# A change to a kernel

A Trainium2 kernel in raw Bass. Each change is traced through the code before it is run; then its result is given, and at the end why.

## The inputs

From the reference program:

~~~python
D_MODEL = 1024
BATCH = 1
SEQ = 256
DEPTH = 2
A_HEADS = 4
A_DK = 64
A_DV = 64
B_HEADS = 8
B_GROUPS = 2
B_HPG = B_HEADS // B_GROUPS
B_DH = 64
C_HEADS = 4
C_DH = 64
MIX_WIDTH = A_HEADS * A_DV + B_HEADS * B_DH + C_HEADS * C_DH
D_FF = 4 * D_MODEL
ROPE_THETA = 500000.0
ROT_DIM = B_DH // 4
EPS = 1e-6
NEG_BIG = -1e30
POS_BIG = 1e30
TINY = 1e-30
HGRN_CHUNK = 64
CMP_BLOCK = 32
CMP_STRIDE = 16
CMP_HIDDEN = 128
SEL_BLOCK = 64
SEL_TOPK = 16
WINDOW = 512
NSA_QBLOCK = 64
FOX_QBLOCK = 128
IN_SPLIT = (
    A_HEADS * A_DK, A_HEADS * A_DK, A_HEADS * A_DV, A_HEADS * A_DV,
    B_HEADS * B_DH,
    B_GROUPS * B_DH, B_GROUPS * B_DH,
    B_GROUPS * B_DH, B_GROUPS * B_DH,
    B_GROUPS * B_DH, B_GROUPS * B_DH,
    3 * B_HEADS,
    C_HEADS * C_DH, C_HEADS * C_DH, C_HEADS * C_DH, C_HEADS,
)
IN_WIDTH = sum(IN_SPLIT)
CTX_LEN = 256
GRID_W = 64
HALF = 0.5
D_FF_2 = 2816
N_ADA = 9
CONV_CH = 384
CONV_K = 31
N_HEADS = 8
Q_LORA = 384
KV_LORA = 256
QK_NOPE = 64
def setup_inputs(seed=0):
    out = dict(first_inputs(seed))
    for name, value in second_inputs(seed + 1).items():
        if name != "x":
            out[name + "_2"] = value
    return out
def setup_inputs(seed=0):
    import zlib
    import numpy as np
    out = dict(_drawn_inputs(seed))
    spreads = {}
    factors = {'norm1_g': 2.701,
     'hgrn_lb_logits': 4.128,
     'hgrn_onorm_g': 7.458,
     'nsa_qn_g': 8.0,
     'nsa_kn_g': 8.0,
     'nsa_cmp_pos': 8.0,
     'fox_qn_g': 8.0,
     'fox_kn_g': 8.0,
     'fox_fb': 54.104,
     'ctx_2': 8.0,
     'c_ctx_2': 3.484,
     'b_ada_2': 5.036,
     'g_ffn1_2': 8.0,
     'g_mix_2': 8.0,
     'b_dw_2': 63.257,
     'ln_g_conv_2': 64.0,
     'ln_b_conv_2': 64.0,
     'b_pw_conv_2': 50.68,
     'g_qnorm_2': 8.0,
     'w_uq_2': 4.855,
     'g_kvnorm_2': 8.0,
     'b_fourier_2': 57.067,
     'b_bgate_2': 41.358,
     'g_ffn2_2': 8.0,
     'g_final_2': 7.745}
    for name, (base, spread) in spreads.items():
        noise = np.random.default_rng([zlib.crc32(name.encode()), seed]).standard_normal(out[name].shape)
        drawn = base * np.exp(spread * noise) if base else spread * noise
        out[name] = jnp.asarray(drawn.astype(out[name].dtype))
    for name, factor in factors.items():
        out[name] = (out[name] * factor).astype(out[name].dtype)
    return out
~~~

## The kernel

This version passes the check below. Parts that the changes do not touch are left out, as marked.

~~~python
from contextlib import ExitStack
import numpy as np
import concourse.bass as bass
from concourse import mybir
F32 = mybir.dt.float32
U32 = mybir.dt.uint32
F32R = mybir.dt.float32r
ALU = mybir.AluOpType
ACT = mybir.ActivationFunctionType
AX_X = mybir.AxisListType.X
P = 128
D = 1024
KT = D // P
T = 256
TT = T // P
DEPTH = 2
EPS = 1e-6
NEG_BIG = -1e30
TINY = 1e-30
DH = 64
LN_SPLIT = 2.0 ** 60
LOG_EXP = "natural_log_exp_and_others"
N_CMP = 15
CMP_L = 32
HG_CHUNK = 64
HG_LEVELS = (32, 16, 8, 4, 2, 1)
FF1 = 4 * D // P
FF2 = 22
CONV_K = 31
PAD = CONV_K // 2
TP = T + 2 * PAD
CT = 3
QH = 8
NOPE = 64
ROPE = 32
QK = NOPE + ROPE
ATTN_SCALE = float(QK) ** -0.5
G4 = 4
COL_GROUP = 32
COL_GROUPS = 4
class Product:
    def __init__(self, chunk, group, n, tiles, split, split0):
        self.chunk, self.group, self.n, self.tiles, self.cpg = chunk, group, n, tiles, len(tiles)
        self.split, self.split0 = split, split0
class Segment:
    def __init__(self, pattern, chunk, times, at):
        self.pattern, self.chunk, self.times, self.at = pattern, chunk, times, at
class Group:
    def __init__(self, m, at, i, per):
        self.m, self.at, self.i, self.per = m, at, i, per
class Unit:
    def __init__(self, kind, tt, h=0, g=0, j=0, first=False, last=False):
        self.kind, self.tt, self.h, self.g, self.j = kind, tt, h, g, j
        self.first, self.last = first, last
SLOTS = 4
SLOT_TILES = 8
def stream_plan():
    plan, chunk, group, split0 = {}, 0, 0, 0
    order = []
    for l in range(DEPTH):
        order += [("in_t", l, 18, (8,), (0,)), ("in_a", l, 7, (8,), ()), ("cmp", l, 2, (8,) * 4, ()),
                  ("ada", l, 72, (8,), ()), ("wo", l, 8, (8,), (0,)),
                  ("up", l, FF1, (8,), (0,)), ("down", l, 8, (8,) * 4, (0, 1, 2, 3))]
    for l in range(DEPTH):
        order += [("ffn1", l, FF2, (8, 8), (0, 1)), ("ffn1_out", l, 8, (8, 8, 6), (1,)),
                  ("conv_in", l, CT, (8, 8), (0, 1)), ("lat_in", l, 10, (8,), (0,)),
                  ("uq", l, QH, (3,), ()), ("uk", l, QH, (2,), ()), ("uv", l, 1, (8,), ()),
                  ("mrg_conv", l, 8, (3, 8), (1,)), ("mrg_four", l, 8, (4, 8), (1,)), ("mrg_mla", l, 8, (4, 8), (1,)),
                  ("mix_out", l, 8, (8,), ()), ("ffn2", l, FF2, (8, 8), (0, 1)),
                  ("ffn2_out", l, 8, (8, 8, 6), (1,))]
    for name, l, n, tiles, split in order:
        plan[name, l] = Product(chunk, group, n, tiles, split, split0)
        chunk += n * len(tiles)
        split0 += n * len(split)
        if name not in ("ada", "uv"):
            group += n
    return plan
PLAN = stream_plan()
def period(chunks):
    return next(n for n in range(2, 2 * SLOTS + 1, 2) if n * chunks % SLOTS == 0)
def segments():
    out, seen, pos = [], {}, 0
    for lin in PLAN.values():
        pattern = lin.tiles if len(set(lin.tiles)) > 1 else lin.tiles[:1]
        times = lin.n * lin.cpg // len(pattern)
        if out and out[-1].pattern == pattern:
            out[-1].times += times
        else:
            out.append(Segment(pattern, pos, times, dict(seen)))
        for w in pattern:
            seen[w] = seen.get(w, 0) + times
        pos += times * len(pattern)
    return out, seen
SEGMENTS, WIDTHS = segments()
CONST_ALL = [("ident", P), ("ones_d", P), ("fold", 2)]
CONST_1 = [("blk64", P), ("rot", P), ("dup", 2 * P), ("rotdup", 2 * P), ("cos", T), ("sin", T),
           ("ccos", 2 * N_CMP), ("csin", 2 * N_CMP), ("causal", P), ("cmask", TT * N_CMP),
           ("cneg", TT * N_CMP), ("own", QH), ("tri", TT * T), ("gtk", TT * T), ("reset", 2 * T), ("lvl", 8 * P)]
CONST_2 = [("ones_ct", P), ("ones_kv", P), ("rot96", P), ("dft_c", 2 * P), ("dft_t", TT * 2 * T), ("mcos", T),
           ("msin", T)]
def columns(items):
    at, out = 0, {}
    for name, n in items:
        out[name] = (at, n)
        at += n
    return out, at
CONST_SETS = [columns(c) for c in (CONST_ALL, CONST_1, CONST_2)]
# ... lines 108 to 111 left out
PARAM_ALL = [("lb", 4), ("cvec", 16), ("gfin", 8), ("bada", 72 * DEPTH)]
PARAM_SETS = [columns(PARAM_ALL), columns([(f"{n}@{l}", c) for l in range(DEPTH) for n, c in PARAM_L1]),
              columns([(f"{n}@@{l}", c) for l in range(DEPTH) for n, c in PARAM_L2])]
def shape_constants():
# ... lines 116 to 137 left out
    def rope(pos):
        ang = (pos.astype(np.float32)[None, :] * inv[:, None]).astype(np.float32)
        cs, sn = np.ones((P, len(pos))), np.zeros((P, len(pos)))
        for b in (0, 8, DH, DH + 8):
            cs[b:b + 8], sn[b:b + 8] = np.cos(ang), np.sin(ang)
        return cs, sn
    c["cos"], c["sin"] = rope(np.arange(T))
    cc, cs = rope(np.arange(N_CMP) * 16 + 31)
    c["ccos"], c["csin"] = np.tile(cc, (1, 2)), np.tile(cs, (1, 2))
# ... lines 147 to 156 left out
    c["reset"] = np.tile((np.arange(2 * T) % HG_CHUNK != 0).astype(float), (P, 1))
# ... lines 158 to 176 left out
    row, col = np.repeat(np.arange(T // 64), 64), np.tile(np.arange(64), T // 64)
# ... lines 178 to 188 left out
def chan(v):
    return v.reshape(-1, P).T
def pack_params(a):
    rows = {}
    def rep(v):
        return np.tile(v.reshape(1, -1), (P, 1))
# ... lines 195 to 199 left out
    for l in range(DEPTH):
        twice = lambda v: np.tile(v.reshape(-1, 1), (2, 1))
        qn, kn = twice(a["nsa_qn_g"][l]), twice(a["nsa_kn_g"][l])
        fq, fk = twice(a["fox_qn_g"][l]), twice(a["fox_kn_g"][l])
        r = {"norm1": chan(a["norm1_g"][l]), "norm2": chan(a["norm2_g"][l]), "onorm": twice(a["hgrn_onorm_g"][l]),
             "qkg": np.concatenate([kn, kn, qn, qn, qn, qn, fq, fq, fk, fk], 1),
             "pos": np.tile(a["nsa_cmp_pos"][l].transpose(2, 0, 1).reshape(DH, -1), (2, 1)),
# ... lines 207 to 223 left out
def tiles(w):
    k, n = w.shape
    m = -(-n // P)
    if n % P:
        w = np.concatenate([w, np.zeros((k, m * P - n), w.dtype)], 1)
    return w.reshape(k // P, P, m, P).transpose(2, 1, 0, 3)
def place(w, at):
    out = np.zeros((w.shape[0], P), w.dtype)
    out[:, at:at + w.shape[1]] = w
    return out
def pack_stream(a):
    out = {w: [] for w in WIDTHS}
    def put(t):
        t = np.ascontiguousarray(t)
        out[t.shape[1]].append(t.reshape(P, -1))
    def halves(t, w):
        for m in range(t.shape[0]):
            for c in range(0, t.shape[2], w):
                put(t[m][:, c:c + w])
    def quads(w):
        t = w.reshape(KT // 2, 2, P, -1, 4 * P).transpose(3, 0, 2, 1, 4)
        for q in range(t.shape[0]):
            for c in range(t.shape[1]):
                put(t[q, c].reshape(P, 8, P))
# ... lines 248 to 255 left out
        for which in range(2):
# ... lines 257 to 264 left out
    def pairs(x, y):
        for m in range(x.shape[0]):
            put(x[m])
            put(y[m])
# ... lines 269 to 294 left out
def channel_major(x):
    return np.ascontiguousarray(x.T.reshape(-1, P, x.shape[0]).transpose(1, 0, 2))
class Semaphores:
    def __init__(self, sem):
# ... lines 299 to 345 left out
        self.att_c = sem("att_c")
        self.att_v = sem("att_v")
        self.att_o = sem("att_o")
        self.stored = sem("stored")
        self.csilu = sem("csilu")
        self.cv_in = sem("cv_in")
        self.cv_done = sem("cv_done")
        self.ln_ms = sem("ln_ms")
        self.ln_cen = sem("ln_cen")
        self.ln_sq = sem("ln_sq")
        self.ln_rs = sem("ln_rs")
        self.ln_n = sem("ln_n")
        self.ln_out = sem("ln_out")
        self.c_sq = sem("c_sq")
        self.c_ms = sem("c_ms")
        self.c_rs = sem("c_rs")
        self.c_n = sem("c_n")
        self.q_rot = sem("q_rot")
        self.q_done = sem("q_done")
        self.kr_rot = sem("kr_rot")
        self.kr_done = sem("kr_done")
        self.v_done = sem("v_done")
        self.f_mm = sem("f_mm")
        self.f_sb = sem("f_sb")
        self.sig_g = sem("sig_g")
        self.silu = sem("silu")
        self.padded = sem("padded")
        self.final = sem("final")
        self.ada_row = sem("ada_row")
        self.ada_t = sem("ada_t")
        self.ada_out = sem("ada_out")
        self.w_hi = sem("w_hi")
        self.w_lo = sem("w_lo")
        self.lo_used = sem("lo_used")
        self.norm_value = sem("norm_value")
        self.norm_hi = sem("norm_hi")
        self.hid_hi = sem("hid_hi")
        self.hid_lo = sem("hid_lo")
        self.split_normed = sem("split_normed")
        self.consts1 = sem("consts1")
        self.mix_hi = sem("mix_hi")
        self.mix_lo = sem("mix_lo")
        self.up_v = sem("up_v")
        self.up_lo = sem("up_lo")
        self.cleared_c = sem("cleared_c")
def kernel_program(nc, streams, consts, params, x_cm, ctx_cm, out_cm, blocks=(1, 2)):
    with ExitStack() as stack:
        free = [-(-nc.sbuf_base // 32) * 32]
        def sb(name, shape, dt=F32):
            at = free[0]
            free[0] += -(-4 * int(np.prod(shape[1:])) // 32) * 32
            assert free[0] <= nc.sbuf_usable_end, name
            return nc.alloc_sbuf_tensor_at(name, shape, dt, offset=at)
        def sem(name):
            return stack.enter_context(nc.semaphore(name))
        ring = sb("ring", [P, SLOTS, SLOT_TILES * P])
        w_hi = sb("w_hi", [P, 2, SLOT_TILES * P], F32R)
        w_lo = sb("w_lo", [P, 2, SLOT_TILES * P], F32R)
        res = sb("res", [P, KT, 2 * T])
        hn_hi = sb("hn_hi", [P, KT, 2 * T], F32R)
        hn_lo = sb("hn_lo", [P, KT, 2 * T], F32R)
        hid = sb("hid", [P, FF2 * 2 * T])
        hid_at = free[0] - 4 * FF2 * 2 * T
        work_at = free[0]
        work = sb("work", [P, 14336])
        up_hi = nc.alloc_sbuf_tensor_at("up_hi", [P, FF1, T], F32R, offset=hid_at)
        up_lo = nc.alloc_sbuf_tensor_at("up_lo", [P, FF1, T], F32R, offset=work_at + 4 * 4608)
# ... lines 413 to 421 left out
        bank = [stack.enter_context(nc.psum_tensor(f"bank{b}", [P, 512], F32)) for b in range(8)]
        def carve(buffer, sizes):
            at, out = 0, []
            for n in sizes:
                out.append(buffer[:, at:at + n])
                at += n
            return out
        def const(k, name, **dims):
            at, n = CONST_SETS[k][0][name]
            v = (con0 if k == 0 else con12)[:, at:at + n]
            return v
        def param(name):
            k = 2 if "@@" in name else 1 if "@" in name else 0
            at, n = PARAM_SETS[k][0][name]
            return (par12 if k else par0)[:, at:at + n]
        limit = sum(x.n * x.cpg for x in PLAN.values()) if 2 in blocks else PLAN["ffn1", 0].chunk
        ident, ones_d = const(0, "ident"), const(0, "ones_d")
        blk64, rot = const(1, "blk64"), const(1, "rot")
# ... lines 440 to 450 left out
        HT = 2 * T
# ... lines 452 to 498 left out
        s = Semaphores(sem)
        def turns(eng, lin, tail=0):
            per = period(lin.cpg)
            first = per if lin.chunk < SLOTS else 0
            end = (lin.n - tail) // per
            if end - first // per < 2:
# ... lines 505 to 507 left out
            for m in range(first):
                yield Group(m, m, 0, per)
            with eng.Fori(first // per, end) as i:
                for j in range(per):
                    yield Group(i * per + j, j, i, per)
            for m in range(end * per, lin.n):
                yield Group(m, m, 0, per)
        def turns_behind(eng, lin):
            per = period(lin.cpg)
            end = (lin.n - 2) // per
            looped = end - 1 >= 2
            for m in range(per if looped else lin.n):
                yield Group(m, m, 0, per), (Group(m - 1, m - 1, 0, per) if m else None)
            if looped:
                with eng.Fori(1, end) as i:
                    for j in range(per):
                        yield Group(i * per + j, j, i, per), Group(i * per + (j - 1), j - 1, i, per)
                for m in range(end * per, lin.n):
                    yield Group(m, m, 0, per), Group(m - 1, m - 1, 0, per)
            yield None, Group(lin.n - 1, lin.n - 1, 0, per)
        def slot_of(lin, g, c):
            return (lin.chunk + g.at * lin.cpg + c) % SLOTS
        def turn_of(lin, g, c):
            return (lin.chunk + g.at * lin.cpg + c) // SLOTS + g.i * (g.per * lin.cpg // SLOTS)
        def wait_weights(pe, lin, g, c):
            pe.wait_ge(landed[slot_of(lin, g, c)], (turn_of(lin, g, c) + 1) * 16)
        def split_number(lin, g, j):
            return lin.split0 + g.at * len(lin.split) + j + g.i * (g.per * len(lin.split))
        def split_high(act, lin, g, j):
            n_split = len(lin.split)
            at = Group(g.m, g.at + j // n_split, g.i, g.per)
            c = lin.split[j % n_split]
            slot, number = slot_of(lin, at, c), split_number(lin, g, j)
            even = (lin.split0 + g.at * n_split + j) % 2
            wait_weights(act, lin, at, c)
            if not (isinstance(number, int) and number < 2):
                act.wait_ge(s.lo_used, number)
            w = lin.tiles[c] * P
            act.activation(w_hi[:, even, 0:w], ring[:, slot, 0:w], ACT.Copy).then_inc(s.w_hi, 1)
        def split_low(eng, lin, g, j):
            n_split = len(lin.split)
            at = Group(g.m, g.at + j // n_split, g.i, g.per)
            c = lin.split[j % n_split]
            slot = slot_of(lin, at, c)
            even = (lin.split0 + g.at * n_split + j) % 2
            number = split_number(lin, g, j)
            eng.wait_ge(s.w_hi, number + 1)
            w = lin.tiles[c] * P
            eng.tensor_tensor(w_lo[:, even, 0:w], ring[:, slot, 0:w], w_hi[:, even, 0:w].bitcast(F32),
                              ALU.subtract).then_inc(s.w_lo, 1)
        def first_split(split, eng, lin):
            split(eng, lin, Group(0, 0, 0, period(lin.cpg)), 0)
        def splits_ahead(split, eng, lin, g, following=None):
            n_split = len(lin.split)
            for j in range(1, n_split + 1):
                if not isinstance(g.m, int) or g.m * n_split + j < lin.n * n_split:
                    split(eng, lin, g, j)
            if following is not None and isinstance(g.m, int) and g.m == lin.n - 1:
                first_split(split, eng, following)
        def wait_split(pe, lin, g, c):
            pe.wait_ge(s.w_lo, split_number(lin, g, lin.split.index(c)) + 1)
        def split_product(pe, lin, g, c, dst, wait_part, x_hi, x_lo, start=True, stop=True, order=None):
            wait_split(pe, lin, g, c)
            number = lin.split0 + g.at * len(lin.split) + lin.split.index(c)
            order = order or range(lin.tiles[c])
            for k in order:
                if g.at == 0:
                    wait_part(0, k)
                mm = pe.matmul(dst, w_lo[:, number % 2, k * P:(k + 1) * P], x_hi(k),
                               start=(start and k == order[0]), stop=False)
                if k == order[0]:
                    mm.then_inc(s.lo_used, 1)
            for k in order:
                high = w_hi[:, number % 2, k * P:(k + 1) * P]
                pe.matmul(dst, high, x_hi(k), start=False, stop=False)
                if g.at == 0:
                    wait_part(1, k)
                mm = pe.matmul(dst, high, x_lo(k), start=False, stop=(stop and k == order[-1]))
            mm.then_inc(used[slot_of(lin, g, c)], 1)
        def normed_hi(w):
            return lambda k: hn_hi[:, k, 0:w]
        def normed_lo(w):
            return lambda k: hn_lo[:, k, 0:w]
        def parity(lin, g):
            return (lin.group + g.at) % 2
        def wait_banks(pe, lin, g):
            before = (lin.group + g.at) // 2 + g.i * (g.per // 2)
            if not (isinstance(before, int) and before == 0):
                pe.wait_ge(drained[parity(lin, g)], before)
        def wait_products(eng, lin, g):
            c = lin.cpg - 1
            eng.wait_ge(used[slot_of(lin, g, c)], turn_of(lin, g, c) + 1)
        def wait_drained(eng, lin, m):
            n = lin.group + m
            eng.wait_ge(drained[n % 2], n // 2 + 1)
        def wait_all_drained(eng, lin):
            for m in range(max(lin.n - 2, 0), lin.n):
                wait_drained(eng, lin, m)
        cs = conds[:, :].rearrange("p (k c) -> p k c", c=COL_GROUP)
        fold = const(0, "fold")
        ADA_QUADS = 72 // 4
        def modulation(l):
            return mods[:, l, :].rearrange("p (n k c) -> p n k c", n=9, k=8)
        def ada_bank(l, q):
            return bank[1 + 2 * ((ADA_QUADS * l + q) % 2)]
        def ada_pe(pe, l, step):
            lin = PLAN["ada", l]
            for m in range(2 * step, min(2 * step + 2, lin.n)):
                g, q, c = Group(m, m, 0, lin.n), m // 4, m % 4
                if c == 0 and ADA_QUADS * l + q >= 2:
                    pe.wait_ge(s.ada_out, ADA_QUADS * l + q - 1)
                wait_weights(pe, lin, g, 0)
# ... lines 620 to 626 left out
            q = (step - 3) // 2
            if step % 2 == 1 and 0 <= q < ADA_QUADS:
                pe.wait_ge(s.ada_row, ADA_QUADS * l + q + 1)
                for j in range(4):
# ... lines 631 to 633 left out
        def ada_act(act, l, step):
            q = (step - 2) // 2
            if step % 2 == 0 and 0 <= q < ADA_QUADS:
                lin = PLAN["ada", l]
                wait_products(act, lin, Group(4 * q + 3, 4 * q + 3, 0, lin.n))
                if ADA_QUADS * l + q >= 1:
                    act.wait_ge(s.ada_t, ADA_QUADS * l + q)
                act.activation(ada_row, ada_bank(l, q)[:, :], ACT.Copy).then_inc(s.ada_row, 1)
        def ada_dve(dve, l, step):
            q = (step - 4) // 2
            if step % 2 == 0 and 0 <= q < ADA_QUADS:
                dve.wait_ge(s.ada_t, ADA_QUADS * l + q + 1)
                c0 = 72 * l + 4 * q
                dve.tensor_tensor(mods[:, l, 8 * q:8 * q + 8].rearrange("p (m c) -> p m c", c=2),
                                  ada_bank(l, q)[:, 0:8].rearrange("p (m c) -> p m c", c=2),
                                  param("bada")[:, c0:c0 + 4].unsqueeze(2).broadcast_to([P, 4, 2]),
                                  ALU.add).then_inc(s.ada_out, 1)
        SHIFT, SCALE, GATE = (0, 3, 6), (1, 4, 7), (2, 5, 8)
        LAST_NORM = 5 * DEPTH
        OUT_LINS = [(a, l) for l in range(DEPTH) for a in ("wo", "down")] + [
            (a, l) for l in range(DEPTH) for a in ("ffn1_out", "mix_out", "ffn2_out")]
        def norm_width(n):
            return T if n < 2 * DEPTH or n >= LAST_NORM - 1 else 2 * T
        def is_split(n):
            return n < LAST_NORM
# ... lines 659 to 678 left out
        def norm_pe(pe, n):
            w = norm_width(n)
            pe.wait_ge(s.squares, KT * (n + 1))
            pe.matmul(bank[7][:, 0:w], ones_d, sumsq[:, 0:w], start=True, stop=True).then_inc(s.mean_sq, 1)
        def norm_low(dve, n, k):
            w = norm_width(n)
            dve.wait_ge(s.norm_hi, KT * n + k + 1)
            l, which = divmod(n - 2 * DEPTH, 3)
            for c in range(w // T):
                t = slice(c * T, (c + 1) * T)
                last = dve.scalar_tensor_tensor(out=hn_lo[:, k, t], in0=sq[:, k, t],
                                                scalar=modulation(l)[:, SHIFT[which], k, c:c + 1],
                                                in1=hn_hi[:, k, t].bitcast(F32), op0=ALU.add, op1=ALU.subtract)
            last.then_inc(s.split_normed, 1)
        EARLY = 6
# ... lines 694 to 717 left out
        def scores(x):
            return bank[4 + x.u % 2]
        def half_scores(x, hh):
            return bank[(4, 5, 0, 2)[2 * (x.u % 2) + hh]]
        def unit_scores(pe, x):
# ... lines 723 to 732 left out
            for hh in range(2):
                rows = slice(hh * DH, hh * DH + DH)
                dst = half_scores(x, hh)[:, 0:x.keys]
                if x.kind == "fox":
                    pe.matmul(dst, qkn[rows, 6 + x.j, q], qkn[rows, 8 + x.j, 0:x.keys], start=True, stop=False)
                else:
                    key = kd[rows, x.g, 0 if x.kind == "slc" else 1, 0:x.keys]
                    pe.matmul(dst, qr[rows, 2 * x.g + x.j, q], key, start=True, stop=False)
            for hh in range(2):
                dst = half_scores(x, hh)[:, 0:x.keys]
                if x.kind == "fox":
                    for st in range(x.kt):
                        pe.matmul(dst, fa[:, st, 2 * x.j + hh, q], gtk[:, st, 0:x.keys], start=False, stop=False)
                mm = pe.matmul(dst[:, x.keys - P:x.keys], ident, causal, start=False, stop=True)
            mm.then_inc(s.att_s, 1)
        def unit_turn(pe, x):
            pe.wait_ge(s.att_p, x.u + 1)
            if x.u >= 1:
                pe.wait_ge(s.att_c, x.u)
            if x.kind == "cmp":
                mm = pe.transpose(bank[6][0:heads_n, 0:P], pr[:, x.u % 2, 0:heads_n], ident)
            else:
                for c in range(2 * x.kt):
                    mm = pe.transpose(bank[6][:, c * P:(c + 1) * P], pr[:, x.u % 2, c * P:(c + 1) * P], ident)
            mm.then_inc(s.att_t, 1)
        VCOL = {"slc": 384, "win": 512, "fox": 640}
        def unit_values(pe, x):
            if x.kind == "cmp":
                return
            pe.wait_ge(s.att_c, x.u + 1)
            if x.first and x.o >= 1:
                pe.wait_ge(s.att_o, x.o)
            if x.kind == "slc":
                h = 4 * x.g + 2 * x.j
                pe.matmul(bank[7][:, 0:P], own_b[0:heads_n, h * DH:(h + 2) * DH], c_pt[0:heads_n, x.tt, :],
                          start=True, stop=False, skip_group_check=True)
            for k in range(x.kt):
                for hh in range(2):
                    head = 2 * x.j + hh if x.kind == "fox" else x.g
                    c0 = VCOL[x.kind] + head * DH
                    mm = pe.matmul(bank[7][hh * DH:(hh + 1) * DH, 0:P], vtok[:, k, c0:c0 + DH],
                                   pt[:, x.v % 2, (hh * x.kt + k) * P:(hh * x.kt + k + 1) * P],
                                   start=(x.kind == "fox" and k == 0), stop=(x.last and k == x.kt - 1),
                                   skip_group_check=True)
            mm.then_inc(s.att_v, 1)
        def attention_pe(pe, l, units):
            unit_scores(pe, units[0])
            for n in range(len(units) + 2):
                if n + 1 < len(units):
                    unit_scores(pe, units[n + 1])
                ada_pe(pe, l, EARLY + n)
                if 1 <= n <= len(units):
                    unit_turn(pe, units[n - 1])
                if n >= 2:
                    unit_values(pe, units[n - 2])
        def unit_max(dve, x):
# ... lines 789 to 791 left out
            if x.kind == "cmp":
                dst = c_sm[:, 0:heads_n].rearrange("p (h k) -> p h k", h=QH)
                pairs_of = c_sm[:, 0:heads_n].rearrange("p (m hh k) -> p m hh k", hh=2, k=N_CMP)
                for hh in range(2):
# ... lines 796 to 799 left out
                dve.drain()
                dve.tensor_reduce(c_max, dst, AX_X, ALU.max)
                dve.drain()
                dve.tensor_tensor(dst, dst, c_max.unsqueeze(2).broadcast_to([P, QH, N_CMP]),
                                  ALU.subtract).then_inc(s.att_m, 1)
                return
# ... lines 806 to 839 left out
        def attention_dve(dve, l, units):
            for n in range(len(units) + 2):
                if n < len(units):
                    unit_max(dve, units[n])
                ada_dve(dve, l, EARLY + n)
                if 1 <= n <= len(units):
                    unit_norm(dve, units[n - 1])
# ... lines 847 to 859 left out
        def unit_copy(act, x):
            act.wait_ge(s.att_t, x.u + 1)
            if x.kind == "cmp":
                act.activation(c_pt[0:heads_n, x.tt, :], bank[6][0:heads_n, 0:P], ACT.Copy).then_inc(s.att_c, 1)
                return
            if x.v >= 2:
                act.wait_ge(s.att_v, x.v - 1)
            n = 2 * x.kt * P
            act.activation(pt[:, x.v % 2, 0:n], bank[6][:, 0:n], ACT.Copy).then_inc(s.att_c, 1)
        def unit_out(act, x):
            if not x.last:
                return
            act.wait_ge(s.att_v, x.v + 1)
            m = 6 + x.j if x.kind == "fox" else 2 + 2 * x.g + x.j
            act.activation(mixt[:, m, x.tt * P:(x.tt + 1) * P], bank[7][:, 0:P],
                           ACT.Copy).then_inc(s.att_o, 1)
        def attention_act(act, l, units):
            for n in range(len(units) + 2):
                if n < len(units):
                    unit_exp(act, units[n])
                if 1 <= n <= len(units):
                    unit_copy(act, units[n - 1])
                if n >= 2:
                    unit_out(act, units[n - 2])
                ada_act(act, l, EARLY + n)
        NL = len(HG_LEVELS)
        HG_STEPS = NL + 3
        MIX_STEPS = EARLY + len(units_block1(0)) + 2
        MIX_ORDER = (2, 3, 4, 5, 6, 7, 0, 1)
        def hg_banks(l, n):
            u = l * HG_STEPS + n
            return u, bank[4 + 2 * (u % 2)], bank[5 + 2 * (u % 2)]
        def hg_decayed(l, n):
            return l * (HG_STEPS - 1) + (n if n < NL + 1 else n - 1)
        def hg_pe(pe, l):
# ... lines 895 to 915 left out
            for kt in range(2):
                for hh in range(2):
                    rows, c0 = slice(hh * DH, hh * DH + DH), 128 + (2 * kt + hh) * DH
                    for tt in range(TT):
                        dst = bank[4][rows, kt * T + tt * P:kt * T + (tt + 1) * P]
                        pe.matmul(dst, vtok[:, tt, c0:c0 + DH], scores_hg[:, hh, kt * 2 + tt, :],
                                  start=True, stop=(tt == 0), skip_group_check=True)
                        if tt == 1:
                            mm = pe.matmul(dst, vtok[:, 0, c0:c0 + DH], scores_far[:, hh, kt, :],
                                           start=False, stop=True, skip_group_check=True)
            mm.then_inc(s.hg_o, 1)
            pe.wait_ge(s.hg_osq, l + 1)
            pe.matmul(bank[5][:, :], blk64, ee, start=True, stop=True).then_inc(s.hg_oms, 1)
        def halves(ap, L):
            v = ap.rearrange("p (b h t) -> p b h t", h=2, t=L)
            return v[:, :, 0, :], v[:, :, 1, :]
        def hg_dve(dve, l):
# ... lines 933 to 965 left out
            for n, L in enumerate(steps):
# ... lines 967 to 981 left out
                else:
# ... lines 983 to 988 left out
                    else:
                        dve.tensor_tensor(er, gr, mid, ALU.subtract).then_inc(s.hg_g, 1)
                if n >= 1 and steps[n - 1] is not None or L == "far":
                    take(n - 1)
                dve.wait_ge(s.hg_e, hg_decayed(l, n) + 1)
                if L == "far":
                    kl, ql = [t.rearrange("p (k h t) -> p k h t", k=2, h=2)[:, :, i, :] for t, i in ((kc, 0), (q8, 1))]
                    eh = ee.rearrange("p (k h t) -> p k h t", k=2, h=2)
                    dst = qk.rearrange("p (k h t) -> p k h t", k=2, h=2)
                    el, er, dl, dr = eh[:, :, 0, :], eh[:, :, 1, :], dst[:, :, 0, :], dst[:, :, 1, :]
                else:
                    kl, ql = halves(kc, L)[0], halves(q8, L)[1]
# ... lines 1001 to 1017 left out
        def hg_act(act, l):
# ... lines 1019 to 1036 left out
            act.activation(hn_hi[:, 0:2, 0:T], mixt[:, 0:2, :], ACT.Copy).then_inc(s.mix_hi, 1)
        def input_product(pe, lin, g, c, dst, norm, w):
            def wait_part(part, k):
                if c == 0:
                    pe.wait_ge((s.norm_hi, s.split_normed)[part], KT * norm + k + 1)
            split_product(pe, lin, g, c, dst, wait_part, normed_hi(w), normed_lo(w))
        def dense_t(pe, lin, norm):
            w = norm_width(norm)
            for g in turns(pe, lin):
                wait_banks(pe, lin, g)
                input_product(pe, lin, g, 0, bank[2 * parity(lin, g)][:, 0:w], norm, w)
        def hid_split_number(lin):
            return [x for x in PLAN.values() if x.split and x.tiles == lin.tiles].index(lin)
        def hidden_product(pe, lin, g, x, w):
            last, row = sum(lin.tiles) - 1, 0
            for c in range(lin.cpg):
                if c in lin.split:
                    split_product(pe, lin, g, c, bank[2 * parity(lin, g)][:, 0:w],
                                  lambda part, k: pe.wait_ge((s.hid_hi, s.hid_lo)[part], KT * hid_split_number(lin) + k + 1),
                                  normed_hi(w), normed_lo(w), start=False, stop=False)
                    row += lin.tiles[c]
                    continue
# ... lines 1059 to 1064 left out
        def block1_pe(pe, l):
# ... lines 1066 to 1097 left out
            for g in turns(pe, lin):
                wait_banks(pe, lin, g)
                pe.wait_ge(s.blocks, 2 * l + g.m + 1)
                for c in range(4):
                    wait_weights(pe, lin, g, c)
                    for i in range(8):
                        mm = pe.matmul(bank[2 * parity(lin, g)][:, 0:2 * N_CMP],
                                       ring[:, slot_of(lin, g, c), i * P:(i + 1) * P],
                                       bc_b[:, (g.m * CMP_L + 8 * c + i) * 2 * N_CMP:(g.m * CMP_L + 8 * c + i + 1) * 2 * N_CMP],
                                       start=(c == 0 and i == 0), stop=(c == 3 and i == 7))
                    mm.then_inc(used[slot_of(lin, g, c)], 1)
            pe.wait_ge(s.rope, 4 * l + 4)
# ... lines 1110 to 1129 left out
            for g in turns(pe, lin):
                wait_banks(pe, lin, g)
                split_product(pe, lin, g, 0, bank[2 * parity(lin, g)][:, 0:T],
                              lambda part, k: pe.wait_ge((s.mix_hi, s.mix_lo)[part], 2 * l + (1 if k >= 2 else 2)),
                              normed_hi(T), normed_lo(T), order=MIX_ORDER)
            norm_pe(pe, 2 * l + 1)
            dense_t(pe, PLAN["up", l], 2 * l + 1)
# ... lines 1137 to 1144 left out
        def block1_act(act, l):
# ... lines 1146 to 1152 left out
            for g, prev in turns_behind(act, lin):
                if g is not None:
                    splits_ahead(split_high, act, lin, g)
                if prev is not None:
                    wait_products(act, lin, prev)
                    act.activation(proj[:, prev.m, :], bank[2 * parity(lin, prev)][:, 0:T],
# ... lines 1159 to 1206 left out
            for g, prev in turns_behind(act, lin):
                if g is not None:
                    splits_ahead(split_high, act, lin, g, PLAN["down", l])
                if prev is not None:
                    wait_products(act, lin, prev)
                    q = parity(lin, prev)
                    act.activation(tmp2[:, q, 0:T], bank[2 * q][:, 0:T], ACT.Relu).then_inc(drained[q], 1)
                    act.drain()
                    if not (isinstance(prev.m, int) and prev.m < 2):
                        act.wait_ge(s.up_lo, prev.m + (FF1 * l - 1))
                    act.activation(tmp3[:, q, 0:T], tmp2[:, q, 0:T], ACT.Square).then_inc(s.up_v, 1)
# ... lines 1218 to 1220 left out
        def after_down(l):
            if l < DEPTH - 1:
                return PLAN["in_t", l + 1]
            return PLAN["ffn1", 0] if 2 in blocks else None
        def norm1_dve(dve, n, gain):
            dve.wait_ge(s.rstd, n + 1)
            for k in range(KT):
                dve.scalar_tensor_tensor(out=sq[:, k, 0:T], in0=res[:, k, 0:T], scalar=gain[:, k:k + 1],
                                         in1=rstd[:, 0:T], op0=ALU.mult, op1=ALU.mult).then_inc(s.norm_value, 1)
            for k in range(KT):
                dve.wait_ge(s.norm_hi, KT * n + k + 1)
                dve.tensor_tensor(hn_lo[:, k, 0:T], sq[:, k, 0:T], hn_hi[:, k, 0:T].bitcast(F32),
                                  ALU.subtract).then_inc(s.split_normed, 1)
        def square(dve, k, c0, c1):
            dve.tensor_tensor(sq[:, 0, c0:c1], res[:, k, c0:c1], res[:, k, c0:c1], ALU.mult)
            dve.drain()
            return dve.tensor_tensor(sumsq[:, c0:c1], sumsq[:, c0:c1], sq[:, 0, c0:c1], ALU.add)
        def add_to_residual(dve, lin, following, context=False):
            dve.drain()
            dve.memset(sumsq, 0.0)
# ... lines 1241 to 1252 left out
        def split_following(dve, lin, g, following):
            if lin.split:
                splits_ahead(split_low, dve, lin, g, following)
            elif following and isinstance(g.m, int) and g.m == lin.n - 1:
                first_split(split_low, dve, following)
        def bounds_dve(dve):
# ... lines 1259 to 1278 left out
        def block1_dve(dve, l):
# ... lines 1280 to 1353 left out
            for g, prev in turns_behind(dve, lin):
                if g is not None:
                    splits_ahead(split_low, dve, lin, g, PLAN["down", l])
                if prev is not None:
                    q = parity(lin, prev)
                    dve.wait_ge(s.up_v, prev.m + (FF1 * l + 1))
# ... lines 1360 to 1389 left out
        def seqs(l):
            return 2 if l < DEPTH - 1 else 1
        def both(ap, w):
            return ap[:, 0:w].rearrange("p (s t) -> p s t", t=T)
# ... lines 1394 to 1406 left out
        def latent_scores(pe, x):
            pe.wait_ge(s.att_e, x.u - 1)
            for j in range(x.heads):
                mm = pe.matmul(scores(x)[:, j * x.keys:(j + 1) * x.keys],
                               q2[0:QK, x.h + j, x.tt * P:(x.tt + 1) * P],
                               k2[0:QK, x.h + j, x.key0:x.key0 + x.keys], start=True, stop=True)
            mm.then_inc(s.att_s, 1)
        def latent_turn(pe, x):
            pe.wait_ge(s.att_p, x.u + 1)
            pe.wait_ge(s.att_c, x.u)
            for k in range(4):
                mm = pe.transpose(bank[6][:, k * P:(k + 1) * P], pr[:, x.u % 2, k * P:(k + 1) * P], ident)
            mm.then_inc(s.att_t, 1)
        def latent_values(pe, x):
            pe.wait_ge(s.att_c, x.u + 1)
            pe.wait_ge(s.att_o, x.o - 1 if x.heads == 1 else x.o)
            kt = 4 // x.heads
            for j in range(x.heads):
                h = x.h + j
                rows = slice((h % 2) * DH, (h % 2) * DH + DH)
                for k in range(kt):
                    mm = pe.matmul(bank[7][rows, 0:P], v2[:, x.key0 // P + k, h * DH:(h + 1) * DH],
                                   pt[:, x.u % 2, (j * kt + k) * P:(j * kt + k + 1) * P],
                                   start=(k == 0), stop=(k == kt - 1), skip_group_check=True)
            mm.then_inc(s.att_v, 1)
        def latent_max(dve, x):
            dve.wait_ge(s.att_s, x.u + 1)
            dve.wait_ge(s.att_e, x.u - 1)
            at = 2 * (x.u % 2)
            dve.tensor_reduce(mx[:, at:at + x.heads], scores(x)[:, :].rearrange("p (j k) -> p j k", j=x.heads),
                              AX_X, ALU.max)
            dve.drain()
            dve.tensor_scalar(negmx[:, at:at + x.heads], mx[:, at:at + x.heads], -ATTN_SCALE, None,
                              ALU.mult).then_inc(s.att_m, 1)
        def latent_norm(dve, x):
            dve.wait_ge(s.att_e, x.u + 1)
            at = 2 * (x.u % 2)
            dve.reciprocal(rcp[:, at:at + x.heads], smu[:, at:at + x.heads])
            dve.drain()
            for j in range(x.heads):
                c = slice(j * x.keys, (j + 1) * x.keys)
                last = dve.tensor_scalar(pr[:, x.u % 2, c], pr[:, x.u % 2, c], rcp[:, at + j:at + j + 1], None,
                                         ALU.mult)
            last.then_inc(s.att_p, 1)
        def latent_exp(act, x):
            act.wait_ge(s.att_m, x.u + 1)
            act.wait_ge(s.att_t, x.u - 1)
            at = 2 * (x.u % 2)
            for j in range(x.heads):
                c = slice(j * x.keys, (j + 1) * x.keys)
                last = act.activation(pr[:, x.u % 2, c], scores(x)[:, c], ACT.Exp, scale=ATTN_SCALE,
                                      bias=negmx[:, at + j:at + j + 1], accum_out=smu[:, at + j:at + j + 1])
            last.then_inc(s.att_e, 1)
        def latent_copy(act, x):
            act.wait_ge(s.att_t, x.u + 1)
            act.wait_ge(s.att_v, x.v - 1)
            act.activation(pt[:, x.u % 2, :], bank[6][:, :], ACT.Copy).then_inc(s.att_c, 1)
        def latent_out(act, x):
            act.wait_ge(s.att_v, x.v + 1)
            rows = slice((x.h % 2) * DH, (x.h % 2) * DH + DH) if x.heads == 1 else slice(0, P)
            act.activation(att[rows, x.h // 2, x.tt * P:(x.tt + 1) * P], bank[7][rows, 0:P],
                           ACT.Copy).then_inc(s.att_o, 1)
        def gated_norm_dve(dve, l, which):
            n = 2 * DEPTH + 3 * l + which
            w = norm_width(n)
            dve.wait_ge(s.rstd, n + 1)
            for k in range(KT):
                for c in range(w // T):
                    t = slice(c * T, (c + 1) * T)
                    last = dve.scalar_tensor_tensor(out=sq[:, k, t], in0=res[:, k, t], scalar=gs[:, which, k, c:c + 1],
                                                    in1=rstd[:, t], op0=ALU.mult, op1=ALU.mult)
                last.then_inc(s.norm_value, 1)
            for k in range(KT):
                norm_low(dve, n, k)
# ... lines 1481 to 1496 left out
        def ffn_pe(pe, l, which):
            n = 2 * DEPTH + 3 * l + which
            w = norm_width(n)
            lin = PLAN["ffn1" if which == 0 else "ffn2", l]
            norm_pe(pe, n)
            gated_pair(pe, lin, n, w)
            wait_all_drained(pe, lin)
            lin = PLAN["ffn1_out" if which == 0 else "ffn2_out", l]
            for g in turns(pe, lin):
                wait_banks(pe, lin, g)
                hidden_product(pe, lin, g, lambda k: hid2[:, k, 0:w], w)
        def gated_pair(pe, lin, n, w):
            for g in turns(pe, lin):
                wait_banks(pe, lin, g)
                for c in range(2):
                    input_product(pe, lin, g, c, bank[2 * parity(lin, g) + c][:, 0:w], n, w)
        def ffn_act(act, l, which):
# ... lines 1514 to 1522 left out
            out = PLAN["ffn1_out" if which == 0 else "ffn2_out", l]
            if not out.split:
                return
            first_split(split_high, act, out)
# ... lines 1527 to 1532 left out
        def after_ffn(l, which):
            if which == 0:
                return PLAN["conv_in", l]
            return PLAN["ffn1", l + 1] if l < DEPTH - 1 else None
        def ffn_dve(dve, l, which):
# ... lines 1538 to 1542 left out
            for g in turns(dve, lin, tail=2):
# ... lines 1544 to 1547 left out
                dve.tensor_tensor(hid2[:, g.m, 0:w], bank[2 * q + 1][:, 0:w], tmp2[:, q, 0:w],
                                  ALU.mult).then_inc(drained[q], 1)
            if out.split:
                first_split(split_low, dve, out)
                for k in range(KT):
# ... lines 1553 to 1557 left out
        def fourier_steps(l):
            first = [(1, c, tt, gp) for c in range(seqs(l)) for tt in range(TT) for gp in range(2)]
            steps = first + [(2, g, 0, 0) for g in range(G4)]
            u0 = sum(len(fourier_steps(i)) for i in range(l))
            return [(u0 + n,) + x for n, x in enumerate(steps)]
        def fourier_pe(pe, l):
            wait_all_drained(pe, PLAN["lat_in", l])
            for u, stage, a, tt, gp in fourier_steps(l):
                b = bank[4 + u % 2]
# ... lines 1567 to 1582 left out
        def fourier_act(act, l):
            for u, stage, a, tt, gp in fourier_steps(l):
                act.wait_ge(s.f_mm, u + 1)
                b = bank[4 + u % 2]
                if stage == 1:
                    act.activation(f1[:, a, tt, 2 * gp:2 * gp + 2, :], b[:, :].rearrange("p (g c) -> p g c", g=2),
                                   ACT.Copy).then_inc(s.f_sb, 1)
                else:
                    act.activation(four[:, a, 0:seqs(l) * T], b[:, 0:seqs(l) * T], ACT.Copy).then_inc(s.f_sb, 1)
        BRANCHES = (("mrg_conv", 3, 0), ("mrg_four", 4, 16), ("mrg_mla", 4, 8))
# ... lines 1593 to 1605 left out
        def after_branch(l, b):
            return PLAN[BRANCHES[b + 1][0], l] if b < 2 else None
        def branch_act(act, l, b, g):
            name, _, tile0 = BRANCHES[b]
            w = seqs(l) * T
            lin = PLAN[name, l]
            bias = param(f"bbg@@{l}").rearrange("p (m c) -> p m c", c=1)
            splits_ahead(split_high, act, lin, g, after_branch(l, b))
            wait_products(act, lin, g)
            act.activation(tmp2[:, parity(lin, g), 0:w], bank[2 * parity(lin, g) + 1][:, 0:w], ACT.Sigmoid,
                           bias=bias[:, g.m + tile0, :]).then_inc(s.sig_g, 1)
        def branch_dve(dve, l, b, g):
# ... lines 1618 to 1631 left out
            else:
                dve.drain()
                dve.tensor_tensor(mrg[:, g.m, 0:w], mrg[:, g.m, 0:w], tmp4[q][:, 0:w],
                                  ALU.add).then_inc(drained[q], 1)
        def between_units(branch, eng, l, n):
            if 0 <= n < 2 * KT:
                branch(eng, l, n // KT, Group(n % KT, n % KT, 0, period(2)))
# ... lines 1639 to 1797 left out
        def block2_dve(dve, l):
# ... lines 1799 to 1865 left out
            for u in range(4):
# ... lines 1867 to 1872 left out
                dve.drain()
                dve.tensor_tensor(dst, dst, t3, ALU.add).then_inc(s.q_done, 1)
                dve.drain()
            units = units_block2(l)
# ... lines 1877 to 1888 left out
        def pad_pool(pool, l):
            wait_all_drained(pool, PLAN["ffn1_out", l])
            if l >= 1:
                pool.wait_ge(s.padded, l)
            pool.memset(cvp_b, 0.0).then_inc(s.padded, 1)
        block = stack.enter_context(nc.Block())
        @block.sync
        def _(sp):
            for seg in SEGMENTS:
# ... lines 1898 to 1902 left out
                def load(k, at, i):
                    for c, w in enumerate(seg.pattern):
                        chunk = seg.chunk + at * n_pat + c
                        slot, turn = chunk % SLOTS, chunk // SLOTS + i * (per * n_pat // SLOTS)
                        if not (isinstance(turn, int) and turn == 0):
                            sp.wait_ge(used[slot], turn)
                        number = k * seg.pattern.count(w) + (seg.at.get(w, 0) + seg.pattern[:c].count(w))
                        sp.dma_start(ring[:, slot, 0:w * P], streams[w][number]).then_inc(landed[slot], 16)
                first = per if seg.chunk < SLOTS else 0
                for k in range(min(first, times)):
# ... lines 1913 to 1927 left out
        def _(pe):
            pe.wait_ge(s.consts, 48)
            pe.wait_ge(s.csilu, 1)
            for l in range(DEPTH):
                block1_pe(pe, l)
            if 2 in blocks:
                for l in range(DEPTH):
                    block2_pe(pe, l)
                norm_pe(pe, LAST_NORM)
# ... lines 1937 to 1985 left out
        def _(pool):
            pool.wait_ge(s.consts, 48)
            for l in range(DEPTH):
                block1_pool(pool, l)
            if 2 in blocks:
                for l in range(DEPTH):
                    pad_pool(pool, l)
                    for g in turns(pool, PLAN["lat_in", l]):
                        split_low(pool, PLAN["lat_in", l], g, 0)
def kernel(**inputs):
# ... lines 1996 to 2002 left out
    def given(name, v):
        arrays[name] = _np.ascontiguousarray(v)
        return nc.dram_tensor(name, v.shape, _mybir.dt.from_np(v.dtype), kind="ExternalInput").ap()
# ... lines 2006 to 2010 left out
    out_cm = nc.dram_tensor("out_cm", (P, KT, T), F32, kind="ExternalOutput").ap()
# ... lines 2012 to 2015 left out
~~~

## The check

Each version is built for the chip and then run in the instruction-level simulator with its race detector on. The run must end, and the outputs must be finite and agree with the reference within bounds. A version can fail by a data race, a semaphore race, a deadlock, NaN or inf, wrong values, a read of memory that it has not written, or a refusal by the build. The simulator fills memory that was never written with NaN and refuses most reads of bytes that still belong to an earlier tile.

## Change 1, to the kernel above

~~~diff
--- before.py
+++ after.py
@@ -39,7 +39,8 @@
 COL_GROUP = 32
 COL_GROUPS = 4
 class Product:
-    def __init__(self, chunk, group, n, tiles, split, split0):
+    def __init__(self, name, chunk, group, n, tiles, split, split0):
+        self.name = name
         self.chunk, self.group, self.n, self.tiles, self.cpg = chunk, group, n, tiles, len(tiles)
         self.split, self.split0 = split, split0
 class Segment:
@@ -69,7 +70,7 @@
                   ("mix_out", l, 8, (8,), ()), ("ffn2", l, FF2, (8, 8), (0, 1)),
                   ("ffn2_out", l, 8, (8, 8, 6), (1,))]
     for name, l, n, tiles, split in order:
-        plan[name, l] = Product(chunk, group, n, tiles, split, split0)
+        plan[name, l] = Product(name, chunk, group, n, tiles, split, split0)
         chunk += n * len(tiles)
         split0 += n * len(split)
         if name not in ("ada", "uv"):
@@ -376,7 +377,8 @@
         self.ada_out = sem("ada_out")
         self.w_hi = sem("w_hi")
         self.w_lo = sem("w_lo")
-        self.lo_used = sem("lo_used")
+        self.hi_begun = sem("hi_begun")
+        self.lo_begun = sem("lo_begun")
         self.norm_value = sem("norm_value")
         self.norm_hi = sem("norm_hi")
         self.hid_hi = sem("hid_hi")
@@ -541,7 +543,7 @@
             even = (lin.split0 + g.at * n_split + j) % 2
             wait_weights(act, lin, at, c)
             if not (isinstance(number, int) and number < 2):
-                act.wait_ge(s.lo_used, number)
+                act.wait_ge(s.lo_begun, number - 1)
             w = lin.tiles[c] * P
             act.activation(w_hi[:, even, 0:w], ring[:, slot, 0:w], ACT.Copy).then_inc(s.w_hi, 1)
         def split_low(eng, lin, g, j):
@@ -552,6 +554,10 @@
             even = (lin.split0 + g.at * n_split + j) % 2
             number = split_number(lin, g, j)
             eng.wait_ge(s.w_hi, number + 1)
+            if not (isinstance(number, int) and number < 2):
+                eng.wait_ge(s.hi_begun, number)
+            if lin.name in ("lat_in", "mrg_conv"):
+                eng.wait_ge(s.w_lo, number)
             w = lin.tiles[c] * P
             eng.tensor_tensor(w_lo[:, even, 0:w], ring[:, slot, 0:w], w_hi[:, even, 0:w].bitcast(F32),
                               ALU.subtract).then_inc(s.w_lo, 1)
@@ -564,25 +570,29 @@
                     split(eng, lin, g, j)
             if following is not None and isinstance(g.m, int) and g.m == lin.n - 1:
                 first_split(split, eng, following)
-        def wait_split(pe, lin, g, c):
-            pe.wait_ge(s.w_lo, split_number(lin, g, lin.split.index(c)) + 1)
         def split_product(pe, lin, g, c, dst, wait_part, x_hi, x_lo, start=True, stop=True, order=None):
-            wait_split(pe, lin, g, c)
             number = lin.split0 + g.at * len(lin.split) + lin.split.index(c)
+            count = split_number(lin, g, lin.split.index(c)) + 1
             order = order or range(lin.tiles[c])
+            def high(k):
+                return w_hi[:, number % 2, k * P:(k + 1) * P]
+            pe.wait_ge(s.w_hi, count)
             for k in order:
                 if g.at == 0:
                     wait_part(0, k)
-                mm = pe.matmul(dst, w_lo[:, number % 2, k * P:(k + 1) * P], x_hi(k),
-                               start=(start and k == order[0]), stop=False)
+                mm = pe.matmul(dst, high(k), x_hi(k), start=(start and k == order[0]), stop=False)
                 if k == order[0]:
-                    mm.then_inc(s.lo_used, 1)
+                    mm.then_inc(s.hi_begun, 1)
             for k in order:
-                high = w_hi[:, number % 2, k * P:(k + 1) * P]
-                pe.matmul(dst, high, x_hi(k), start=False, stop=False)
                 if g.at == 0:
                     wait_part(1, k)
-                mm = pe.matmul(dst, high, x_lo(k), start=False, stop=(stop and k == order[-1]))
+                pe.matmul(dst, high(k), x_lo(k), start=False, stop=False)
+            pe.wait_ge(s.w_lo, count)
+            for k in order:
+                mm = pe.matmul(dst, w_lo[:, number % 2, k * P:(k + 1) * P], x_hi(k), start=False,
+                               stop=(stop and k == order[-1]))
+                if k == order[0]:
+                    mm.then_inc(s.lo_begun, 1)
             mm.then_inc(used[slot_of(lin, g, c)], 1)
         def normed_hi(w):
             return lambda k: hn_hi[:, k, 0:w]
~~~

### Trace

1. Hunks in order.
- `Product.__init__` and `stream_plan` add `name`; no number changes.
- `Semaphores`: `lo_used` goes, `hi_begun` and `lo_begun` come.
- `split_high`: the wait before writing `w_hi[:, even]` becomes `lo_begun >= number - 1`.
- `split_low`: it gains `hi_begun >= number` and, for `lat_in` and `mrg_conv`, `w_lo >= number`.
- `wait_split` goes.
- `split_product`: the order becomes high by x_hi, high by x_lo, low by x_hi. It waits on `w_hi` first and on `w_lo` before the third pass. `start` moves to the first high matmul and `stop` to the last low one.

2. Names. `Product(name, chunk, ...)` matches the new signature, and no printed line still calls `wait_split` or `lo_used`. The left-out lines of `block1_pe` and `branch_pe` cannot be checked for that. `high(k)` closes over `number`, set three lines earlier. Its slices are the former F32R slices, so every operand keeps its dtype and memory.

3. Can `w_hi` be overwritten early? Take split 2 (slot 0): ACT waits `lo_begun >= 1`, the completion of product 0's first low matmul. Both high passes of product 0 were issued before it, and the Trainium skill's TensorE page states that MATMULs start and complete in program order, so the PE reads of slot 0 are over. The other reader is `split_low` 0. PE executed `wait_ge(s.w_lo, 1)` before that low matmul, so this read is over too. For a middle split 101 the values are `lo_begun >= 100`, product 99 and `w_lo >= 100`: the same relation. Across chunks of different width the buffer index is still number modulo 2. Closed by `eng.wait_ge`'s counterpart in PE, `pe.wait_ge(s.w_lo, count)`.

4. Can `w_lo` be overwritten early? Split 2 waits `hi_begun >= 2`, the completion of product 1's first high matmul. Product 0's low matmuls precede it on PE, so they are complete. Splits 0 and 1 have no previous tenant. A wait of `number - 1` would be too weak here, but the line has `number`.

5. Are reads ordered after writes? PE reads `w_hi` after `w_hi >= count`, with count = number + 1, and `w_lo` after the same count there. `split_low` keeps `w_hi >= number + 1`. x_hi is read after `wait_part(0, k)` for every k, in the first pass at `g.at == 0`. x_lo follows `wait_part(1, k)`. The third pass rereads x_hi, already covered. For `wo`, MIX_ORDER starts at k=2 with `mix_hi >= 2l+1`, and k 0 and 1 wait for 2l+2 before their matmul. For a gated pair at `g.at == 0`, c=1 has no part waits, but c=0 of the same group waited for all eight k.

6. PSUM flags. For k = order[0], start is true on the high matmul; all later ones are false until the last low matmul, which stops. With `start=False` from `hidden_product`, nothing clears the bank midway. The three passes sum the same three products, so only fp32 rounding order changes.

7. Does PE reach a bank too early now that `w_lo` no longer gates its first matmul? `wait_banks` still precedes the printed products. The harder case is `wo`, writing bank 0 or 2 after `half_scores` used them: the drained counters know nothing of attention. PE has executed `att_p >= x.u + 1` for the last unit in `unit_turn` and `att_c >= x.u + 1` in `unit_values`, and then `mix_hi`. The handoff from scores through normalization to the transpose therefore stands without `w_lo`; the left-out body of `unit_norm` limits what can be quoted. For `ffn1`, bank 1 or 3 last served `ada_bank`; `norm_pe` waits `squares` and the parts wait `norm_hi` first.

8. Does ACT lose an order that it used elsewhere? The former wait implied that product number-2 was complete and number-1 begun; now it implies only that number-2's low pass has begun. `branch_act` writes `tmp2[:, q]` after `wait_products(act, lin, g)`, whose PE predecessor includes the bank's drained wait on DVE. The up loop writes `tmp3` behind `up_lo`, and `tmp2` is read by ACT itself with a drain. Overwriting `hn_hi` for the hidden split in `ffn_act` is in left-out lines. The former wait gave only the last product's first matmul, not its completion, so it could not by itself order that overwrite.

9. Ring release. `used` is incremented on the last low matmul, after PE waited for `w_lo`, whose split in turn waited for `w_hi`. Both readers of the ring slot are finished when SP reloads it.

10. Semaphore ownership. `hi_begun` and `lo_begun` have PE as sole incrementer in the printed code. `w_lo` has DVE and Pool. The former chain ordered them: split n needed product n-1, which needed `w_lo >= n`. That is gone, since `hi_begun >= n` needs only `w_hi`. At conv_in to lat_in, layer 0, with block 1 holding 2 × (18+8+32+32) = 180 splits, then ffn1 44, ffn1_out 8, conv_in 6: the first lat_in number is 238. Pool waits `w_lo >= 238`, all DVE increments, before making the 239th. Pool's ten are 238 to 247; `uq`, `uk` and `uv` have no split, and mrg_conv begins at 248, where DVE waits `w_lo >= 248`. Later DVE splits follow on its queue. `lat_in` in layer 1 carries the same name. The last conv_in product's wait for 238 cannot be met by Pool's increment, as Pool waits for 238 itself. `block1_pool` is left out; nothing printed shows a split there.

11. Loops. `turns(pool, lat_in)`: per = period(1) = 4, n = 10, end = 2, first = 0, so Fori runs 0..1 and then m = 8, 9. Numbers are 238 + at + 4i: 238 to 245, then 246, 247. Buffer parity repeats, since 4 is even.

12. Deadlock? Split_low n waits for product n-1's first high matmul, which needs split_high n-1, banks, part 0 and earlier products. The former split_low n needed all these through `w_hi >= n+1` and `lo_used >= n`. Split_high n now needs product n-2's first low matmul: its parts and `w_lo >= n-1`, both formerly needed as well. PE's completion conditions are only reordered. DVE's mrg_conv wait on Pool was likewise implied before through the last lat_in product. Each new precondition is a subset of the former ones on unchanged queue orders, so no new cycle can form.

13. Weighing. No fault follows from the printed lines. The riskiest new access is ACT overwriting `w_hi[:, even]` after `lo_begun >= number - 1`, closed by PE's `wait_ge(s.w_lo, count)` standing before the low pass. The two-engine `w_lo` counter is closed by the name-conditioned wait. The remaining risk is in left-out lines that might use a removed name, or another engine that splits in block 1. The forecast is a pass.

Verdict before the run: it passes the check (chance of passing: 86 in 100).

### Result

The version passed the check. It also gave the right result on a Trainium2 chip.

## Why change 1 passed

A near version failed with a semaphore race:

~~~text
SemaphoreRace: Pool (I-16705) increments semaphore 189:w_lo from 238 to 239 and is not ordered after PE (I-5456)'s wait for it >= 238, which can be met by DVE (I-14684) (incremented it to 238) and also by this update: on hardware the wait may pass after either.
~~~

From that version to this one:

~~~diff
--- before.py
+++ after.py
@@ -40,5 +40,6 @@
 COL_GROUPS = 4
 class Product:
-    def __init__(self, chunk, group, n, tiles, split, split0):
+    def __init__(self, name, chunk, group, n, tiles, split, split0):
+        self.name = name
         self.chunk, self.group, self.n, self.tiles, self.cpg = chunk, group, n, tiles, len(tiles)
         self.split, self.split0 = split, split0
@@ -70,5 +71,5 @@
                   ("ffn2_out", l, 8, (8, 8, 6), (1,))]
     for name, l, n, tiles, split in order:
-        plan[name, l] = Product(chunk, group, n, tiles, split, split0)
+        plan[name, l] = Product(name, chunk, group, n, tiles, split, split0)
         chunk += n * len(tiles)
         split0 += n * len(split)
@@ -556,4 +557,6 @@
             if not (isinstance(number, int) and number < 2):
                 eng.wait_ge(s.hi_begun, number)
+            if lin.name in ("lat_in", "mrg_conv"):
+                eng.wait_ge(s.w_lo, number)
             w = lin.tiles[c] * P
             eng.tensor_tensor(w_lo[:, even, 0:w], ring[:, slot, 0:w], w_hi[:, even, 0:w].bitcast(F32),
~~~

The easiest place to break is the `w_lo` counter, raised by DVE and, for `lat_in`, by Pool. Before the change, split n could not start until `lo_used >= n`, after PE's wait for `w_lo >= n`. Now `split_high` waits for `lo_begun >= number - 1`, and `split_low` for `hi_begun >= number`. Product 237's first high matmul meets that for split 238 before PE reaches `pe.wait_ge(s.w_lo, count)` with count 238.

The near version stopped there: Pool raised `w_lo` from 238 to 239 unordered with PE's wait for 238, which DVE's increment to 238 should meet. Pool's increment on top of 237 could also have met it, while DVE's low half of split 237 was unfinished. An increment that could stand in for one that a wait counts must be ordered after that wait or after the increments that the wait counts, and Pool's was ordered after neither.

The line `eng.wait_ge(s.w_lo, number)` under `if lin.name in ("lat_in", "mrg_conv")` puts Pool's first increment after DVE's 238th, and DVE's first for `mrg_conv` (split 248) after Pool's ten.

The buffers hold as well. `w_hi` is rewritten only after a low matmul that followed both high passes and the `w_lo` wait; `w_lo` only after the next product's first high matmul. Both use the TensorE page's statement that MATMULs start and complete in program order.

The trace in hindsight. Step 10 decided it: it found two incrementers, the lost chain and the boundary at 238, and closed it with the line that the near version lacked. Its sum recounts as 180 + 44 + 8 + 6 = 238, with `mrg_conv` at 248.

Step 7 is false in part: "For `ffn1`, bank 1 or 3 last served `ada_bank`" holds for layer 0; in layer 1 the `ffn2` pair of layer 0 used them since, through `bank[2 * parity(lin, g) + c]`.

Steps 2, 7 and 8 rest partly on left-out lines (`branch_pe`, `unit_norm`, `ffn_act`), and step 10 on those of `block1_pool`. The pass settles these doubts for this build and the simulated schedule; the chip result was right as well.

To carry over. When a change loosens a handshake around a semaphore that two engines increment in turn, check at each handover that the new engine's first increment is still ordered after the old engine's last, or after the waits that count the old engine's increments.
